# A change to a kernel

A Trainium2 kernel in raw Bass. Each change is traced through the code before it is run; then its result is given, and at the end why.

## The inputs

From the reference program:

~~~python
D_MODEL = 1024
BATCH = 1
SEQ = 256
DEPTH = 2
HEAD_DIM = 64
N_HEADS_A = 4
N_HEADS_B = 4
N_HEADS_C = 4
N_HEADS_D = 4
WA = N_HEADS_A * HEAD_DIM
WB = N_HEADS_B * HEAD_DIM
WC = N_HEADS_C * HEAD_DIM
WD = N_HEADS_D * HEAD_DIM
MIX_WIDTH = WA + WB + WC + WD
DIFF_HALF = HEAD_DIM // 2
Q_BLOCK = 128
MOBA_BLOCK = 256
MOBA_TOPK = 3
DSA_Q_RANK = 128
DSA_KV_RANK = 128
IDX_HEADS = 4
IDX_DIM = 64
DSA_TOPK_MAX = 256
T5_BUCKETS = 32
T5_MAX_DIST = 128
N_BIAS_HEADS = N_HEADS_A + N_HEADS_B + N_HEADS_D
D_FF = 2816
CONV_WIDTH = 3
EPS = 1e-6
NEG = -1e30
SPLIT_SIZES = (WA, WA, WA,
               WB, WB, WB,
               WC, WC, WC, N_HEADS_C, WC,
               DSA_Q_RANK, DSA_KV_RANK, IDX_DIM, IDX_HEADS)
IN_COLS = sum(SPLIT_SIZES)
kernel_name = "hybrid_parallel_heads_diff_moba_fox_dsa_convffn"
_drawn_inputs = setup_inputs
def setup_inputs(seed: int = 0) -> dict:
    key = jax.random.key(seed)
    ks = jax.random.split(key, 20)
    f32 = jnp.float32
    def nrm(k, shape, scale):
        return jax.random.normal(k, shape, f32) * scale
    return {
        "x": nrm(ks[0], (BATCH, SEQ, D_MODEL), 1.0),
        "c": nrm(ks[1], (BATCH, D_MODEL), 1.0),
        "w_ada": nrm(ks[2], (DEPTH, D_MODEL, 6 * D_MODEL), D_MODEL ** -0.5),
        "b_ada": nrm(ks[3], (DEPTH, 6 * D_MODEL), 0.02),
        "norm1_gain": 1.0 + nrm(ks[4], (DEPTH, D_MODEL), 0.02),
        "w_in": nrm(ks[5], (DEPTH, D_MODEL, IN_COLS), D_MODEL ** -0.5),
        "f_bias": 2.0 + nrm(ks[6], (DEPTH, N_HEADS_C), 0.5),
        "diff_lambda": nrm(ks[7], (DEPTH, 4, DIFF_HALF), 0.1),
        "diff_subln_gain": 1.0 + nrm(ks[8], (DEPTH, HEAD_DIM), 0.02),
        "w_dq_up": nrm(ks[9], (DEPTH, DSA_Q_RANK, WD), DSA_Q_RANK ** -0.5),
        "w_didx_q": nrm(ks[10], (DEPTH, DSA_Q_RANK, IDX_HEADS * IDX_DIM), DSA_Q_RANK ** -0.5),
        "w_dkv_up": nrm(ks[11], (DEPTH, DSA_KV_RANK, 2 * WD), DSA_KV_RANK ** -0.5),
        "w_out": nrm(ks[12], (DEPTH, MIX_WIDTH, D_MODEL), MIX_WIDTH ** -0.5),
        "t5_table": nrm(ks[13], (T5_BUCKETS, N_BIAS_HEADS), 0.5),
        "norm2_gain": 1.0 + nrm(ks[14], (DEPTH, D_MODEL), 0.02),
        "w_ffn_up": nrm(ks[15], (DEPTH, D_MODEL, 2 * D_FF), D_MODEL ** -0.5),
        "ffn_conv_w": nrm(ks[16], (DEPTH, CONV_WIDTH, 2 * D_FF), CONV_WIDTH ** -0.5),
        "ffn_conv_b": nrm(ks[17], (DEPTH, 2 * D_FF), 0.02),
        "w_ffn_down": nrm(ks[18], (DEPTH, D_FF, D_MODEL), D_FF ** -0.5),
        "final_gain": 1.0 + nrm(ks[19], (D_MODEL,), 0.02),
    }
def setup_inputs(seed=0):
    import zlib
    import numpy as np
    out = dict(_drawn_inputs(seed))
    spreads = {}
    factors = {'norm1_gain': 4.199,
     'diff_lambda': 3.941,
     'diff_subln_gain': 7.942,
     'norm2_gain': 2.919,
     'ffn_conv_b': 3.515,
     'final_gain': 2.887}
    for name, (base, spread) in spreads.items():
        noise = np.random.default_rng([zlib.crc32(name.encode()), seed]).standard_normal(out[name].shape)
        drawn = base * np.exp(spread * noise) if base else spread * noise
        out[name] = __import__('jax').numpy.asarray(drawn.astype(out[name].dtype))
    for name, factor in factors.items():
        out[name] = (out[name] * factor).astype(out[name].dtype)
    return out
~~~

## The kernel

This version passes the check below. Parts that the changes do not touch are left out, as marked.

~~~python
import math
from contextlib import ExitStack
import concourse.bass as bass
import numpy as np
from concourse import mybir
F32 = mybir.dt.float32
F32R = mybir.dt.float32r
ACT = mybir.ActivationFunctionType
ALU = mybir.AluOpType
AX = mybir.AxisListType
P = 128
EPS = 1e-6
BIG = 1e30
TAKEN = -3e38
D_MODEL, SEQ, DEPTH, D_FF = 1024, 256, 2, 2816
HEAD, HALF, HEADS = 64, 32, 4
GROUP = HEADS * HEAD
KT = D_MODEL // P
TT = SEQ // P
UC = 256
FT = D_FF // P
STEPS = FT // 2
BUCKETS, T5_MAX = 32, 128
TOPK = min(256, SEQ // 4)
C_FC = 9 * GROUP
IN_COLS = C_FC + HEADS + GROUP + 2 * P + HEAD + HEADS
TAIL = IN_COLS - C_FC
T_GC, T_LAT = HEADS, HEADS + GROUP
T_KIDX = T_LAT + 2 * P
T_WIDX = T_KIDX + HEAD
IN_UNITS = [("tail", 512, TAIL - 512), ("tail", 256, 256), ("tail", 0, 256)]
NARROW = TAIL - 512
IN_UNITS += [(what, g, UC) for g in range(3) for what in "qkv"]
NI = len(IN_UNITS)
NO = D_MODEL // UC
PER_LAYER = NI + NO + 3 * STEPS
RAW = 3
MAPS = [(0, h, c) for h in range(4) for c in range(2)] + [(g, h, 0) for g in (1, 2, 3) for h in range(4)]
NM = len(MAPS)
SCALE = [HALF ** -0.5, HEAD ** -0.5, HEAD ** -0.5, HEAD ** -0.5]
# ... lines 41 to 43 left out
VROWS = [64 + 2 * FT, 4 * FT, 2 * FT + KT]
def bucket_rows():
    y = np.arange(384)
    dist = SEQ - 1 - y
    exact = BUCKETS // 2
    d = np.maximum(dist, 0)
    ratio = np.maximum(d, 1).astype(np.float32) / np.float32(exact)
    large = exact + (np.log(ratio) / np.float32(math.log(T5_MAX / exact)) * np.float32(BUCKETS - exact)).astype(np.int32)
    bucket = np.where(d < exact, d, np.minimum(large, BUCKETS - 1))
    rows = np.zeros((BUCKETS + 1, 384), np.float32)
    rows[bucket, y] = dist >= 0
    rows[BUCKETS] = dist < 0
    return rows
NA = 6 * D_MODEL // UC
SETUP_ADA = NA // 3
def mlp_pair(l, j):
    return [("pair", l + 1, 2)] if l + 1 < DEPTH and j == 0 else []
def mlp_ada(l, j):
    first = 4 + 2 * j
    return [("ada", l + 1, u) for u in range(first, first + 2)] if l + 1 < DEPTH and first < NA else []
# ... lines 64 to 78 left out
def layer_schedule(l):
# ... lines 80 to 85 left out
    at = [0]
    def next_sum():
        if len(summed) == 2 or not late:
            s.extend(("column",) + e[1:] for e in summed[:1 if late else 2])
            del summed[:1 if late else 2]
        if late:
            summed.append(late.pop(0))
            s.append(summed[-1])
    def values(ms):
        for m in ms:
            s.append(("values", m))
            if m % 4 == 3:
                s.append(("heads", m // 4))
            if m == 7:
                s.append(("subln", 0))
            if m == 9:
                s.append(("subln_end", 0))
    def maps(n):
        nonlocal scored, turned
        for m in scored:
            s.append(("probs", m))
        values(turned)
        turned = scored
        scored = list(range(at[0], min(at[0] + n, NM)))
        at[0] += len(scored)
        if scored:
            s.append(("scores", scored[0]))
        for m in scored:
            s.append(("softmax", m))
    for k in range(KT):
        s += [("unit", 0, k, k + 1), ("unit", 1, k, k + 1)]
    s += [("evac", 0), ("evac", 1), ("narrow", 0)]
    s += pairs[0:1]
    s += [("flip", 0)] if l == 0 else []
    s += [("split_hi", 3), ("latents_norm", 0), ("split_lo", 3), ("unit", 2, 0, 4)]
    s += [("pair_turn",) + e[1:] for e in pairs[0:1]]
    s += pairs[1:2]
    s += [("unit", 2, 4, KT), ("evac", 2), ("latents", 0)]
    s += [("pair_turn",) + e[1:] for e in pairs[1:2]]
    next_sum()
    s += [("split_hi", 4), ("split_lo", 4)]
    s += [("split_hi", 5), ("split_lo", 5), ("forget", 0)]
    for i in range(3, NI):
        s += [("unit", i, 0, KT), ("evac", i)]
        if i == 3:
            s.append(("latents_up", 0))
        if i == 4:
            s += [("forget_up", 0), ("index", 0), ("index", 1)]
        if i == 5:
            s += [("index", 2), ("index", 3)]
        s.append(("split_hi", i + RAW))
        if i >= 5:
            maps(2)
        next_sum()
        if i != NI - 1:
            s.append(("split_lo", i + RAW))
        if i >= 5:
            s += choose[:2 if i in (6, 7) else 1]
            choose = choose[2 if i in (6, 7) else 1:]
    s.append(("turn", 0))
    maps(2)
    s.append(("split_lo", NI + 2))
    s.append(("unit", NI, 0, 2))
    next_sum()
    s.append(("turn", 1))
    maps(2)
    s += [("unit", NI, 2, 4), ("unit", NI + 1, 0, 4)]
    next_sum()
    maps(2)
    s += [("turn", 2), ("unit", NI + 2, 0, 4)]
    next_sum()
    maps(0)
    s += [("unit", NI, 4, 6)]
    maps(0)
    s += [("unit", NI + 1, 4, 6), ("turn", 3), ("unit", NI + 2, 4, 6)]
    next_sum()
    assert not late and not summed
    if l + 1 < DEPTH:
        s.append(("pair", l + 1, 0))
    for i in range(NI, NI + NO):
        s.append(("unit", i, 6 if i < NI + 3 else 0, KT))
        if i == NI and l + 1 < DEPTH:
            s.append(("pair_turn", l + 1, 0))
        if i + RAW < NI + NO + 2:
            s.append(("split_hi", i + RAW))
        s.append(("resid", i - NI))
        if i > NI:
            s.append(("mean", i - NI - 1))
        if i + RAW < NI + NO + 2:
            s.append(("split_lo", i + RAW))
    s.append(("mean", NO - 1))
    return s
def trunk(nc, x, c, w_ada, b_ada, norm1_gain, w_in, f_bias, diff_lambda, diff_subln_gain, w_dq_up,
          w_didx_q, w_dkv_up, w_out, t5_table, norm2_gain, w_ffn_up, ffn_conv_w, ffn_conv_b,
          w_ffn_down, final_gain, buckets, out):
    DIRECT = direct_units()
    DSLOTS = 3
    direct_at = {u: a for a, u in enumerate(DIRECT)}
    schedules = [layer_schedule(l) for l in range(DEPTH)]
    lam_init = [0.8 - 0.6 * math.exp(-0.3 * l) for l in range(DEPTH)]
    with ExitStack() as ctx:
        def sb(name, shape, dt=F32):
            return ctx.enter_context(nc.sbuf_tensor(name, shape, dt))
        def sem(name):
            return ctx.enter_context(nc.semaphore(name))
        bank = [ctx.enter_context(nc.psum_tensor(f"bank{i}", [P, 512], F32)) for i in range(8)]
# ... lines 192 to 194 left out
        direct = [sb(f"direct{i}", [P, KT * UC]) for i in range(DSLOTS)]
# ... lines 196 to 212 left out
        cond = sb("cond", [P, KT, 32])
# ... lines 214 to 242 left out
        toeplitz = nc.dram_tensor("toeplitz", (3 * HEADS, 384), F32, kind="Internal").ap()
# ... lines 244 to 260 left out
        FLIP_BANKS = [2, 3, 4, 5, 6, 2]
# ... lines 262 to 266 left out
        raw_in = [sem(f"raw_in{i}") for i in range(RAW)]
        direct_in = [sem(f"direct_in{i}") for i in range(DSLOTS)]
        small_in = sem("small_in")
        x_in = sem("x_in")
# ... lines 271 to 274 left out
        bias_in = sem("bias_in")
        flip_ready = sem("flip_ready")
        flip_read = sem("flip_read")
        c_in = sem("c_in")
        c_turned = sem("c_turned")
        table_in = sem("table_in")
        diag_up = sem("diag_up")
        vec_turned = sem("vec_turned")
        x_turned = sem("x_turned")
        cond_ready = sem("cond_ready")
        lam_sem = sem("lam_sem")
        tab_ready = sem("tab_ready")
        lam_exp = sem("lam_exp")
        vec_in = sem("vec_in")
        tap_ready = sem("tap_ready")
        out_part = [sem(f"out_part{t}") for t in range(TT)]
        hi_done = sem("hi_done")
        lo_done = sem("lo_done")
        unit_used = sem("unit_used")
        direct_used = sem("direct_used")
        ada_summed = sem("ada_summed")
        ada_added = sem("ada_added")
        mod_ready = sem("mod_ready")
        mod_done = sem("mod_done")
        ada_rows = sem("ada_rows")
        ada_turned = sem("ada_turned")
        x_new = sem("x_new")
        squares = sem("squares")
        ms_ready = sem("ms_ready")
        ms_inv = sem("ms_inv")
        rooted = sem("rooted")
        diagonal_ready = sem("diagonal_ready")
        rstd_ready = sem("rstd_ready")
        scaled = sem("scaled")
        act_hi_ready = sem("act_hi_ready")
        act_lo_ready = sem("act_lo_ready")
        in_read = sem("in_read")
        narrow_turned = sem("narrow_turned")
        narrow_read = sem("narrow_read")
        lat_root = sem("lat_root")
        lat_ready = sem("lat_ready")
        latT_ready = sem("latT_ready")
        latT_read = sem("latT_read")
# ... lines 318 to 358 left out
        def unit_no(l, i):
            return PER_LAYER * l + i
        def vector_rows(l, t):
            return 2 * FT if (l, t) == (1, 2) else VROWS[t]
        def wait_raw(eng, n):
            eng.wait_ge(raw_in[n % RAW], 16 * (n // RAW + 1))
        def wait_used(eng, a):
            if DIRECT[a][1:] in sum_no and DIRECT[a][0] == "ada":
                eng.wait_ge(ada_summed, sum_no[DIRECT[a][1:]] + 1)
            else:
                eng.wait_ge(direct_used, product_no[DIRECT[a]] + 1)
        def direct_value(a):
            return 16 * sum(3 if DIRECT[b][0] == "dsa" else 1 for b in range(a % DSLOTS, a + 1, DSLOTS))
        def unit_bank(i):
            return bank[i % 2 if i < NI else i - NI]
        def ada_no(l, u):
            return NA * l + u
        def unit_width(i):
            return IN_UNITS[i][2] if i < NI else UC
        def unit_shape(i):
            return KT * unit_width(i)
        pair_no, sum_no = {}, {}
        for u in range(0, SETUP_ADA, 2):
            pair_no[(0, u)] = len(pair_no)
        for l in range(DEPTH):
            for e in schedules[l] + [e for j in range(STEPS) for e in mlp_pair(l, j) + mlp_ada(l, j)]:
                if e[0] == "pair":
                    pair_no[e[1:]] = len(pair_no)
                elif e[0] == "ada":
                    sum_no[e[1:]] = len(sum_no)
        product_no = {}
        for e in DIRECT:
            if e[0] == "dsa" or e[1:] not in sum_no:
                product_no[e] = len(product_no)
        SC = HEADS + NM
        turn_order = []
        for st, i in [e[:2] for e in schedules[0]]:
            if st == "probs":
                turn_order.append(("probs", i))
            elif st == "turn":
                turn_order += [("turn", i, 0)]
        NT = len(turn_order)
        turn_no = {k: n for n, k in enumerate(turn_order)}
        act_frees, dve_frees, freed_by = 0, 0, []
        for n, k in enumerate(turn_order):
            if k[0] == "turn":
                freed_by.append(("lo", k[1]))
            elif n % 2 == 0:
                act_frees += 1
                freed_by.append(("act", act_frees))
            else:
                dve_frees += 1
                freed_by.append(("dve", dve_frees))
        def wait_turned(eng, l, n, slack=0):
            kind, k = freed_by[n]
            if kind == "act":
                eng.wait_ge(pt_act, act_frees * l + k)
            elif kind == "dve":
                eng.wait_ge(pt_dve, dve_frees * l + k)
            else:
                eng.wait_ge(turn_lo, 4 * l + k + 1)
        block = ctx.enter_context(nc.Block())
        @block.sync
        def _(sp):
            def rows(t, first, src, n):
                sp.dma_start(rows_in[first:first + n, :, t, :], src.rearrange("l (r n) -> r l n", n=P)).then_inc(
                    rows_sem[min(t, 1)], 16)
            def load_direct(a):
                kind, l, u = DIRECT[a]
                if a >= DSLOTS:
                    wait_used(sp, a - DSLOTS)
                slot = direct[a % DSLOTS]
                if kind == "ada":
                    sp.dma_start(slot[:, :].rearrange("p (k n) -> p k n", k=KT),
                                 w_ada[l].rearrange("(k p) n -> p k n", p=P)[:, :, u * UC:(u + 1) * UC]).then_inc(
                        direct_in[a % DSLOTS], 16)
                else:
                    sp.dma_start(slot[:, 0:256], w_dq_up[l]).then_inc(direct_in[a % DSLOTS], 16)
                    sp.dma_start(slot[:, 256:512], w_didx_q[l]).then_inc(direct_in[a % DSLOTS], 16)
                    sp.dma_start(slot[:, 512:1024], w_dkv_up[l]).then_inc(direct_in[a % DSLOTS], 16)
            def load_unit(l, i):
                n = unit_no(l, i)
# ... lines 441 to 452 left out
            def load_mlp(l, o, what, j):
                n = unit_no(l, NI + NO + o)
                sp.wait_ge(lo_done, n - RAW + 1)
                dst = raw[n % RAW]
                if what == "down":
                    src = w_ffn_down[l, j * UC:(j + 1) * UC, :].rearrange("(f p) n -> p f n", p=P)
                    dst = dst[:, :].rearrange("p (f n) -> p f n", f=2)
                else:
                    c0 = j * UC + (D_FF if what == "value" else 0)
                    src = w_ffn_up[l].rearrange("(k p) n -> p k n", p=P)[:, :, c0:c0 + UC]
                    dst = dst[:, :].rearrange("p (k n) -> p k n", k=KT)
                sp.dma_start(dst, src).then_inc(raw_in[n % RAW], 16)
# ... lines 465 to 528 left out
            sp.wait_ge(stored, 16 * TT)
        @block.gpsimd
        def _(pool):
            nc.gpsimd.memset(ident[:, :], 0.0)
            nc.gpsimd.memset(reverse[:, :], 0.0)
            nc.gpsimd.memset(upto[:, :], 1.0)
            nc.gpsimd.memset(mean_w[:, :], 1.0 / D_MODEL)
            nc.gpsimd.memset(one[:, :], 1.0)
            nc.gpsimd.memset(minus_half[:, :], -0.5)
            nc.gpsimd.memset(ones[:, :], 1.0)
            nc.gpsimd.memset(half[:, :], 0.5).then_inc(consts, 1)
            pool.wait_ge(consts, 1)
            nc.gpsimd.affine_select(out=ident[:, :], in_=ident[:, :], compare_op=ALU.not_equal, fill=1.0, base=0,
                                    pattern=[[-1, P]], channel_multiplier=1)
            nc.gpsimd.affine_select(out=upto[:, :], in_=upto[:, :], compare_op=ALU.is_ge, fill=0.0, base=0,
                                    pattern=[[1, SEQ]], channel_multiplier=-1).then_inc(consts, 1)
            nc.gpsimd.affine_select(out=reverse[:, :], in_=reverse[:, :], compare_op=ALU.not_equal, fill=1.0,
                                    base=1 - P, pattern=[[1, P]], channel_multiplier=1).then_inc(consts, 1)
            def ada_sum(l, u):
                a, n = direct_at[("ada", l, u)], sum_no[(l, u)]
                w = direct[a % DSLOTS]
                pool.wait_ge(direct_in[a % DSLOTS], direct_value(a))
                nc.gpsimd.tensor_tensor(w[:, :].rearrange("p (k n) -> p k n", k=KT),
                                        w[:, :].rearrange("p (k n) -> p k n", k=KT),
                                        cond[:, :, 0:1].to_broadcast([P, KT, UC]), ALU.mult).then_inc(ada_added, 1)
                for step in range(1, 3):
                    pool.wait_ge(ada_added, 3 * n + step)
                    m = KT * UC >> step
                    nc.gpsimd.tensor_tensor(w[:, 0:m], w[:, 0:m], w[:, m:2 * m], ALU.add).then_inc(ada_added, 1)
                pool.wait_ge(ada_added, 3 * n + 3)
                pool.wait_ge(ada_turned, ada_no(l, u) - 1)
                half = slice((u % 2) * UC, (u % 2 + 1) * UC)
                nc.gpsimd.tensor_tensor(ada_row[:, half], w[:, 0:UC], w[:, UC:2 * UC], ALU.add).then_inc(ada_summed, 1)
            def inverse_root(n):
                pool.wait_ge(ms_inv, n + 1)
                nc.gpsimd.tensor_tensor(root[:, :], root[:, :], minus_half[:, :], ALU.pow).then_inc(rooted, 1)
            inverse_root(0)
            for l in range(DEPTH):
                if l:
                    inverse_root(2 * l)
                for e in schedules[l]:
                    if e[0] == "ada":
                        ada_sum(e[1], e[2])
                    elif e[0] == "latents_norm":
                        pool.wait_ge(lat_inv, l + 1)
                        nc.gpsimd.tensor_tensor(lat_ss[:, :], lat_ss[:, :], half[:, 0:4], ALU.pow).then_inc(lat_root, 1)
                    elif e[0] == "subln":
                        pool.wait_ge(sub_ss, l + 1)
                        nc.gpsimd.tensor_tensor(nrm[:, :], nrm[:, :], half[:, :], ALU.pow).then_inc(sub_root, 1)
                    elif e[0] == "forget":
                        pool.wait_ge(lf_ready, l + 1)
                        nc.gpsimd.tensor_copy(lf_wide, fz[:, 3, :].unsqueeze(2).to_broadcast([P, TT * HEADS, P])).then_inc(
                            lfw_ready, 1)
                    elif e[0] == "choose" and e[1] == 0:
                        pool.wait_ge(idx_acc, 2 * HEADS * (l + 1))
                        nc.gpsimd.affine_select(out=score[:, 0::2, :], in_=score[:, 0::2, :], compare_op=ALU.is_ge,
                                                fill=-BIG, base=0, pattern=[[0, 2], [-1, P]],
                                                channel_multiplier=1).then_inc(score_masked, 1)
                    elif e[0] == "forget_up":
                        for h in range(HEADS):
                            pool.wait_ge(ck_ready, HEADS * l + h + 1)
                            nc.gpsimd.affine_select(out=own_bias[:, h, 0::2, :], in_=own_bias[:, h, 0::2, :],
                                                    compare_op=ALU.is_ge, fill=BIG, base=0,
                                                    pattern=[[0, 2], [-1, P]], channel_multiplier=1).then_inc(
                                own_ready, 1)
                    elif e[0] == "softmax" and MAPS[e[1]][0] == 2:
                        h = MAPS[e[1]][1]
                        pool.wait_ge(chosen, l + 1)
                        if l == 0 and h == 0:
                            pool.wait_ge(flip_read, 6)
                        pool.wait_ge(low_ready, 2 * (NM * l + e[1]) + 2)
                        nc.gpsimd.tensor_tensor(own_bias[:, h, 0, :], score[:, 0, :], bias[:, 2 * HEADS + h, P:2 * P],
                                                ALU.add)
# ... lines 602 to 610 left out
        def _(pe):
            def product3(dst, lhs, rhs, first, last, check=False):
                (lh, ll), (rh, rl) = lhs, rhs
                pe.matmul(dst, lh, rh, start=first, stop=False, skip_group_check=check)
                pe.matmul(dst, lh, rl, start=False, stop=False, skip_group_check=check)
                return pe.matmul(dst, ll, rh, start=False, stop=last, skip_group_check=check)
            def ada(l, u):
                if (l, u) != (0, 0):
                    pe.wait_ge(mod_ready, ada_no(l, u))
                for half in range(2):
                    a = direct_at[("ada", l, u + half)]
                    pe.wait_ge(direct_in[a % DSLOTS], direct_value(a))
                    w = direct[a % DSLOTS][:, :].rearrange("p (k n) -> p k n", k=KT)
                    for i in range(2):
# ... lines 625 to 629 left out
            def ada_turn(l, u):
                pe.wait_ge(ada_rows, pair_no[(l, u)] + 1)
                for ct in range(4):
                    mm = pe.transpose(bank[7][:, ct * P:(ct + 1) * P], ada_row[:, ct * P:(ct + 1) * P], ident[:, :])
                mm.then_inc(ada_turned, 2)
            def ada_columns(l, u, n):
                pe.wait_ge(mod_ready, ada_no(l, u))
                pe.wait_ge(ada_summed, sum_no[(l, u)] + n)
                for ct in range(2 * n):
                    c0 = (u % 2) * UC + ct * P
                    mm = pe.matmul(bank[7][:, ct:ct + 1], ada_row[:, c0:c0 + P], ones[:, 0:1], start=True, stop=True)
                mm.then_inc(ada_turned, n)
                turned[0] = ada_no(l, u + n)
            turned = [SETUP_ADA]
            def mean_of(n, p):
                pe.wait_ge(squares, 4 * n + p + 1)
                if n and p == 0:
                    pe.wait_ge(mod_ready, turned[0])
                for k in (2 * p, 2 * p + 1):
                    for t in range(TT):
                        mm = pe.matmul(bank[7][:, t:t + 1], wide[:, k, t * P:(t + 1) * P], mean_w[:, :],
                                       start=(k == 0 and t == 0), stop=(k == KT - 1), skip_group_check=True)
                if p == KT // 2 - 1:
                    mm.then_inc(ms_ready, 1)
            def spread(n):
                for t in range(TT):
                    pe.wait_ge(diagonal_ready, TT * n + t + 1)
                    mm = pe.matmul(rstd[:, t * P:(t + 1) * P], ones[:, :], diagonal[:, t, :], start=True, stop=True,
                                   skip_group_check=True)
                mm.then_inc(rstd_ready, 1)
            def mean_square(n):
                for p in range(KT // 2):
                    mean_of(n, p)
                spread(n)
            def unit_product(l, i, bk, wait_act=None, k0=0, k1=KT):
# ... lines 665 to 669 left out
                if width < P:
                    for k in range(k0, k1):
                        if wait_act is not None:
                            pe.wait_ge(act_lo_ready, wait_act + k + 1)
                        mm = product3(bk[0:width, 0:SEQ], (wh[:, k, :], wl[:, k, :]), (act_hi[:, k, :], act_lo[:, k, :]),
# ... lines 675 to 677 left out
                for k in range(k0, k1):
                    for t in range(2):
                        if wait_act is not None and t == 0:
                            pe.wait_ge(act_lo_ready, wait_act + k + 1)
                        s = slice(t * P, (t + 1) * P)
# ... lines 683 to 690 left out
            def turn_rows(b, c0, l, t):
                n = vector_rows(l, t)
                return pe.transpose(bank[b][:, c0:c0 + n], rows_in[0:n, l, t, :], ident[0:n, 0:n])
# ... lines 694 to 747 left out
            for l in range(DEPTH):
# ... lines 749 to 751 left out
                for e in schedules[l]:
# ... lines 753 to 802 left out
                    elif st == "latents_up":
                        pe.wait_ge(latT_read, 2 * l + 2)
                        a = direct_at[("dsa", l, 0)]
                        pe.wait_ge(direct_in[a % DSLOTS], direct_value(a))
                        w = direct[a % DSLOTS]
                        for b, c0, src in ((2, 0, 0), (3, 256, 0), (4, 512, 1)):
# ... lines 809 to 878 left out
                def up(j, which):
                    o = 0 if j == 0 and which == 0 else 1 if j == 0 else 3 * j - 1 + which
                    if j > 0:
                        pe.wait_ge(conv_read, 2 * (STEPS * l + j - 1) + which + 1)
                    mm = unit_product(l, NI + NO + o, bank[which], KT * (norm + 1) if j == 0 and which == 0 else None)
                    mm.then_inc(unit_used, 1)
# ... lines 885 to 916 left out
                    for k in range(4):
                        mm = pe.transpose(bank[2 * q + t][:, k * P:(k + 1) * P], final[:, 4 * q + k, t * P:(t + 1) * P],
                                          ident[:, :])
                    mm.then_inc(finT_ready, 1)
        @block.scalar
        def _(act):
            def split_hi(n, width=UC):
                wait_raw(act, n)
                if n >= RAW:
                    act.wait_ge(unit_used, n - RAW + 1)
                nc.scalar.activation(w_hi[n % RAW][:, 0:KT * width], raw[n % RAW][:, 0:KT * width],
                                     ACT.Copy).then_inc(hi_done, 1)
            def squares_of(n):
                for p in range(KT // 2):
                    act.wait_ge(x_new, 4 * n + p + 1)
                    nc.scalar.activation(wide[:, 2 * p:2 * p + 2, :], xT[:, 2 * p:2 * p + 2, :], ACT.Square).then_inc(
                        squares, 1)
            def take_rows(l, u):
                wait_used(act, direct_at[("ada", l, u)])
                wait_used(act, direct_at[("ada", l, u + 1)])
                nc.scalar.activation(ada_row[:, :], bank[7][:, :], ACT.Copy).then_inc(ada_rows, 1)
            def modulated(n, l, shift):
                for k in range(KT):
                    act.wait_ge(scaled, KT * n + k + 1)
                    nc.scalar.activation(act_hi[:, k, :], wide[:, k, :], ACT.Identity,
                                         bias=mod[:, l, shift + k:shift + k + 1]).then_inc(act_hi_ready, 1)
            act.wait_ge(c_turned, 1)
            nc.scalar.activation(cond[:, :, :], bank[0][:, 0:KT].unsqueeze(2).to_broadcast([P, KT, 32]),
                                 ACT.Silu).then_inc(cond_ready, 1)
            act.wait_ge(diag_up, 1)
            nc.scalar.activation(diag[:, :], bank[6][0:3 * HEADS, 0:384], ACT.Copy, scale=-1.0).then_inc(diag_ready, 1)
            act.wait_ge(vec_turned, 1)
            nc.scalar.activation(vec[:, :, 0:VROWS[0]], bank[1][:, 0:DEPTH * P].rearrange(
                "p (l r) -> p l r", l=DEPTH)[:, :, 0:VROWS[0]], ACT.Copy).then_inc(vec_in, 1)
            take_rows(0, 0)
            squares_of(0)
            act.wait_ge(vec_turned, 2)
            for l in range(DEPTH):
                for t in (1, 2):
                    n, c0 = vector_rows(l, t), P * (2 * l + t - 1)
                    nc.scalar.activation(vec[:, l, P * t:P * t + n], bank[0][:, c0:c0 + n], ACT.Copy).then_inc(vec_in, 1)
            take_rows(0, 2)
            take_rows(0, 4)
            act.wait_ge(lam_sem, 1)
            nc.scalar.activation(lam_ex[:, :], lam_ex[:, :], ACT.Exp).then_inc(lam_exp, 1)
            for i in range(2):
                split_hi(i, unit_width(i))
            take_rows(0, 6)
            for l in range(DEPTH):
                if l > 0:
                    squares_of(2 * l)
                modulated(2 * l, l, 0)
                split_hi(unit_no(l, 2), unit_width(2))
                for e in schedules[l]:
                    st, i = e[0], e[1]
                    if st == "split_hi":
                        split_hi(unit_no(l, i), unit_width(i))
                    elif st == "flip":
                        for n, b in enumerate(FLIP_BANKS):
                            act.wait_ge(flip_ready, n + 1)
                            nc.scalar.activation(bias[:, 2 * n:2 * n + 2, :],
                                                 bank[b][:, :].rearrange("p (h k) -> p h k", h=2), ACT.Copy).then_inc(
                                flip_read, 1)
                    elif st == "narrow":
                        act.wait_ge(narrow_turned, l + 1)
                        nc.scalar.activation(tail[:, :, TAIL - NARROW:TAIL], bank[6][:, 0:TT * NARROW].rearrange(
                            "p (t n) -> p t n", t=TT), ACT.Copy).then_inc(narrow_read, 1)
                    elif st == "pair_turn":
                        take_rows(e[1], e[2])
                    elif st == "evac":
                        kind, g, width = IN_UNITS[i]
                        act.wait_ge(unit_used, unit_no(l, i) + 1)
                        src = bank[i % 2][:, 0:2 * width].rearrange("p (t n) -> p t n", t=2)
                        if width < P:
                            nc.scalar.activation(narrow, bank[i % 2][0:width, 0:SEQ], ACT.Copy).then_inc(in_read, 1)
                        elif kind == "tail":
                            nc.scalar.activation(tail[:, :, g:g + width], src, ACT.Copy).then_inc(in_read, 1)
                        elif kind == "v":
                            nc.scalar.activation(v_sb[:, g, :, :], src, ACT.Copy).then_inc(in_read, 1)
                        else:
                            nc.scalar.activation(qkT[:, g, "qk".index(kind), :, :], src, ACT.Copy,
                                                 scale=-SCALE[g] if kind == "q" else 1.0).then_inc(in_read, 1)
                    elif st == "latents_norm":
                        act.wait_ge(narrow_read, l + 1)
                        nc.scalar.activation(ki_twice, tail[:, :, T_KIDX:T_KIDX + HEAD].unsqueeze(2).to_broadcast(
                            [P, TT, 2, HEAD]), ACT.Copy).then_inc(ki_ready, 1)
                    elif st == "latents":
# ... lines 1004 to 1007 left out
                    elif st == "latents_up":
                        two = lambda b: bank[b][:, :].rearrange("p (t n) -> p t n", t=2)
                        act.wait_ge(up_ready, 3 * l + 1)
                        nc.scalar.activation(qkT[:, 3, 0, :, :], two(2), ACT.Copy, scale=-SCALE[3]).then_inc(up_read, 1)
                        act.wait_ge(up_ready, 3 * l + 2)
                        nc.scalar.activation(qiT[:, :, :], two(3), ACT.Copy,
                                             scale=HEAD ** -0.5 * HEADS ** -0.5).then_inc(up_read, 1)
                        act.wait_ge(up_ready, 3 * l + 3)
                        nc.scalar.activation(qkT[:, 3, 1, :, :], two(4), ACT.Copy).then_inc(up_read, 1)
                        wait_used(act, direct_at[("dsa", l, 0)])
                        nc.scalar.activation(v_sb[:, 3, :, :], two(5), ACT.Copy).then_inc(up_read, 1)
                    elif st == "forget":
                        act.wait_ge(fz_ready, 2 * l + 2)
                        nc.scalar.activation(fz[:, 1, :], fz[:, 1, :], ACT.Exp, scale=-1.0).then_inc(fe_ready, 1)
                        nc.scalar.activation(gate_c, gate_c, ACT.Tanh,
                                             scale=0.5).then_inc(gate_exp, 1)
                        act.wait_ge(fe_ready, 2 * l + 1)
                        nc.scalar.activation(fz[:, 1, :], fz[:, 1, :], ACT.Ln, bias=one[:, :]).then_inc(fe_ready, 1)
# ... lines 1026 to 1032 left out
                    elif st == "forget_up":
                        act.wait_ge(cum_ready, 2 * l + 1)
                        nc.scalar.activation(ncq[:, :], bank[7][:, 128:128 + TT * HEADS], ACT.Copy,
                                             scale=-1.0).then_inc(ncq_ready, 1)
                        act.wait_ge(ncq_ready, l + 1)
                        act.wait_ge(cum_ready, 2 * l + 2)
                        for h in range(HEADS):
                            ck = bank[4 + h // 2][:, (h % 2) * SEQ:(h % 2 + 1) * SEQ]
                            nc.scalar.activation(own_bias[:, h, 0, :], ck[:, 0:P], ACT.Identity, bias=ncq[:, h:h + 1])
                            nc.scalar.activation(own_bias[:, h, 1:3, :], ck.rearrange("p (b k) -> p b k", b=2),
                                                 ACT.Identity, bias=ncq[:, HEADS + h:HEADS + h + 1]).then_inc(ck_ready, 1)
                    elif st == "softmax":
                        m = NM * l + i
# ... lines 1046 to 1073 left out
                def last_tap(j, which):
                    o = which if j == 0 else 3 * j - 1 + which
                    act.wait_ge(unit_used, first + o + 1)
                    if j > 0:
                        act.wait_ge(prod_done, STEPS * l + j)
                    for f in range(2):
                        ch = which * FT + 2 * j + f
                        nc.scalar.activation(conv[:, which, f, :], bank[which][:, f * SEQ:(f + 1) * SEQ], ACT.Identity,
                                             scale=vec[:, l, V_W2 + ch:V_W2 + ch + 1],
                                             bias=vec[:, l, V_CB + ch:V_CB + ch + 1]).then_inc(tap_ready, 1)
                for j in range(STEPS):
                    if j < STEPS - 1:
                        split_hi(first + 3 * j + 2)
                    last_tap(j, 0)
                    for e in mlp_pair(l, j):
                        take_rows(e[1], e[2])
                    if j < STEPS - 1:
                        split_hi(first + 3 * j + 3)
                    last_tap(j, 1)
                    act.wait_ge(conv_read, 2 * (STEPS * l + j) + 1)
                    nc.scalar.activation(silu, conv[:, 0, :, :], ACT.Silu).then_inc(silu_ready, 1)
                    split_hi(first + (3 * j + 4 if j < STEPS - 1 else 3 * STEPS - 1))
                    act.wait_ge(prod_done, STEPS * l + j + 1)
                    if j > 0:
                        act.wait_ge(unit_used, first + 3 * j + 2)
                    nc.scalar.activation(mlp_hi[:, :, :], prod, ACT.Copy).then_inc(mlp_hi_ready, 1)
                if l + 1 < DEPTH:
                    for i in range(2):
                        split_hi(unit_no(l + 1, i), unit_width(i))
            squares_of(2 * DEPTH)
            act.wait_ge(rooted, 2 * DEPTH + 1)
            for q in range(2):
                act.wait_ge(finT_ready, 2 * q + 2)
                nc.scalar.activation(x_tok[:, 1, 512 * q:512 * q + 512], bank[2 * q + 1][:, :], ACT.Identity,
                                     scale=root[:, 1:2]).then_inc(out_part[1], 1)
        @block.vector
        def _(dve):
            count = [0]
            def own(ins):
                count[0] += 1
                ins.then_inc(dve_own, 1)
                dve.wait_ge(dve_own, count[0])
            def split_lo(n, width=UC):
                dve.wait_ge(hi_done, n + 1)
                s = slice(0, KT * width)
                nc.vector.tensor_tensor(w_lo[n % RAW][:, s], raw[n % RAW][:, s], w_hi[n % RAW][:, s].bitcast(F32),
                                        ALU.subtract).then_inc(lo_done, 1)
            def mean_plus(n):
                dve.wait_ge(ms_ready, n + 1)
                nc.vector.tensor_scalar(root[:, :], bank[7][:, 0:TT], EPS, None, ALU.add).then_inc(ms_inv, 1)
            def inverse(n):
                mean_plus(n)
                dve.wait_ge(rooted, n + 1)
                for t in range(TT):
                    nc.vector.tensor_scalar(diagonal[:, t, :], ident[:, :], root[:, t:t + 1], None,
                                            ALU.mult).then_inc(diagonal_ready, 1)
            def modulated(n, l, which):
                dve.wait_ge(rstd_ready, n + 1)
                shift = 3 * KT * which
                def low_half(k):
                    dve.wait_ge(act_hi_ready, KT * n + k + 1)
                    nc.vector.scalar_tensor_tensor(act_lo[:, k, :], wide[:, k, :], mod[:, l, shift + k:shift + k + 1],
                                                   act_hi[:, k, :].bitcast(F32), ALU.add, ALU.subtract).then_inc(
                        act_lo_ready, 1)
                for k in range(KT):
                    nc.vector.scalar_tensor_tensor(wide[:, k, :], xT[:, k, :], amp[:, which, k:k + 1], rstd,
                                                   ALU.mult, ALU.mult).then_inc(scaled, 1)
                    if k >= 2:
                        low_half(k - 2)
                low_half(KT - 2)
                low_half(KT - 1)
            def residual(l, gate, p, src):
                for k in range(2):
                    kt = 2 * p + k
                    ins = nc.vector.scalar_tensor_tensor(xT[:, kt, :], src[:, k * SEQ:(k + 1) * SEQ],
                                                         mod[:, l, gate * KT + kt:gate * KT + kt + 1], xT[:, kt, :],
                                                         ALU.mult, ALU.add)
                ins.then_inc(x_new, 1)
            def take_mod(l, u):
                n = ada_no(l, u + 2)
                dve.wait_ge(ada_turned, n)
                s = slice(2 * u, 2 * u + 4)
                nc.vector.tensor_reduce(mod[:, l, s], bank[7][:, :].rearrange("p (c g r) -> p c g r", g=4, r=32)[:, :, :, 0],
                                        AX.X, ALU.add).then_inc(mod_ready, 2)
                dve.wait_ge(mod_ready, n)
                nc.vector.tensor_tensor(mod[:, l, s], mod[:, l, s], vec[:, l, V_BADA + 2 * u:V_BADA + 2 * u + 4],
                                        ALU.add).then_inc(mod_done, 1)
            def take_columns(l, u, n):
                dve.wait_ge(ada_turned, ada_no(l, u + n))
                nc.vector.tensor_tensor(mod[:, l, 2 * u:2 * (u + n)], bank[7][:, 0:2 * n],
                                        vec[:, l, V_BADA + 2 * u:V_BADA + 2 * (u + n)], ALU.add).then_inc(mod_ready, n)
            def wait_mod(n):
                dve.wait_ge(mod_ready, n)
                dve.wait_ge(mod_done, sum(ada_no(*p) < n for p in pair_no))
            def amplitudes(l, which):
                v = V_N2 if which else V_N1
                own(nc.vector.scalar_tensor_tensor(amp[:, which, :], mod[:, l, KT * (3 * which + 1):KT * (3 * which + 2)],
                                                   1.0, vec[:, l, v:v + KT], ALU.add, ALU.mult))
# ... lines 1172 to 1197 left out
            for l in range(DEPTH):
# ... lines 1199 to 1204 left out
                for e in schedules[l]:
# ... lines 1206 to 1232 left out
                    elif st == "forget":
                        dve.wait_ge(in_read, NI * l + 3)
                        own(nc.vector.tensor_tensor(fz[:, 0, :].rearrange("p (t h) -> p t h", t=TT), tail[:, :, 0:HEADS],
                                                    fb[:, l, :].unsqueeze(1).to_broadcast([P, TT, HEADS]), ALU.add))
                        nc.vector.scalar_tensor_tensor(fz[:, 1, :], fz[:, 0, :], -1.0, fz[:, 0, :], ALU.mult, ALU.max).then_inc(fz_ready, 1)
                        nc.vector.tensor_scalar(fz[:, 2, :], fz[:, 0, :], 0.0, None, ALU.min).then_inc(fz_ready, 1)
                        dve.wait_ge(fe_ready, 2 * l + 2)
# ... lines 1240 to 1242 left out
                    elif st == "index":
                        for h in (i,):
# ... lines 1245 to 1247 left out
                            for t, b in ((0, slice(0, 1)), (1, slice(1, 3))):
                                w = tail[:, t, T_WIDX + h:T_WIDX + h + 1]
                                if h == 0:
                                    nc.vector.tensor_scalar(score[:, b, :], relu[0][:, b, :], w, None,
                                                            ALU.mult).then_inc(idx_acc, 1)
                                else:
                                    nc.vector.scalar_tensor_tensor(score[:, b, :], relu[h % 2][:, b, :], w,
                                                                   score[:, b, :], ALU.mult, ALU.add).then_inc(idx_acc, 1)
                    elif st == "choose":
                        if i == 0:
# ... lines 1258 to 1262 left out
                        if i == TOPK // 8 - 1:
                            nc.vector.tensor_scalar(score[:, :, :], score[:, :, :], TAKEN / 2, BIG, ALU.is_gt,
                                                    ALU.mult).then_inc(chosen, 1)
                    elif st == "softmax":
                        g, h, comp = MAPS[i]
# ... lines 1268 to 1293 left out
                    elif st == "heads":
# ... lines 1295 to 1300 left out
                        ins = nc.vector.tensor_tensor(dst, o, r, ALU.mult)
                        ins.then_inc(o_read, 1)
                        if i < 2:
                            dve.wait_ge(o_read, 5 * l + i + 1)
# ... lines 1305 to 1309 left out
                        elif g == 2:
                            dve.wait_ge(o_read, 5 * l + i + 1)
                            nc.vector.tensor_tensor(heads_out[:, 2, :, :], heads_out[:, 2, :, :], gate_c,
                                                    ALU.mult).then_inc(group_ready, 1)
                        else:
                            dve.wait_ge(o_read, 5 * l + i + 1)
# ... lines 1316 to 1323 left out
                    elif st == "subln_end":
# ... lines 1325 to 1328 left out
                        nc.vector.tensor_tensor(a_heads, a_heads, gain64[:, l, :].unsqueeze(1).to_broadcast(
                            [P, TT * HEADS, HEAD]), ALU.mult).then_inc(group_ready, 1)
                    elif st == "turn":
                        n = turn_no[("turn", i, 0)]
# ... lines 1333 to 1346 left out
                def taps(j, which):
                    dve.wait_ge(tap_ready, 4 * (STEPS * l + j) + 2 * which + 2)
                    for tap, lag in ((V_W1, 1), (V_W0, 2)):
                        for f in range(2):
# ... lines 1351 to 1355 left out
                            if lag == 1:
                                ins.then_inc(dve_own, 1)
                                count[0] += 1
                        if lag == 1:
                            dve.wait_ge(dve_own, count[0])
                    ins.then_inc(conv_read, 1)
                for j in range(STEPS):
                    if j < STEPS - 1:
# ... lines 1364 to 1371 left out
                    dve.wait_ge(conv_read, 2 * (STEPS * l + j) + 2)
                    nc.vector.tensor_tensor(prod, silu, conv[:, 1, :, :], ALU.mult).then_inc(prod_done, 1)
                    split_lo(first + (3 * j + 4 if j < STEPS - 1 else 3 * STEPS - 1))
                    dve.wait_ge(mlp_hi_ready, STEPS * l + j + 1)
# ... lines 1376 to 1381 left out
                for p in range(KT // 2):
# ... lines 1383 to 1387 left out
                    if l + 1 == DEPTH:
                        dve.wait_ge(x_new, 4 * 2 * DEPTH + p + 1)
                        for k in (2 * p, 2 * p + 1):
                            nc.vector.tensor_scalar(final[:, k, :], xT[:, k, :], vec[:, 0, V_FIN + k:V_FIN + k + 1], None,
                                                    ALU.mult).then_inc(fin_ready, 1)
                if l + 1 < DEPTH:
                    split_lo(unit_no(l + 1, 1), unit_width(1))
            mean_plus(2 * DEPTH)
            dve.wait_ge(rooted, 2 * DEPTH + 1)
            for q in range(2):
                dve.wait_ge(finT_ready, 2 * q + 1)
                nc.vector.tensor_scalar(x_tok[:, 0, 512 * q:512 * q + 512], bank[2 * q][:, :], root[:, 0:1], None,
                                        ALU.mult).then_inc(out_part[0], 1)
def kernel(**inputs):
    import concourse.bacc as bacc
# ... lines 1403 to 1409 left out
    args = [nc.dram_tensor(n, a.shape, mybir.dt.from_np(a.dtype), kind="ExternalInput").ap() for n, a in arrays.items()]
    args.append(nc.dram_tensor("out_0", (1, SEQ, D_MODEL), F32, kind="ExternalOutput").ap())
# ... lines 1412 to 1415 left out
~~~

## The check

Each version is built for the chip and then run in the instruction-level simulator with its race detector on. The run must end, and the outputs must be finite and agree with the reference within bounds. A version can fail by a data race, a semaphore race, a deadlock, NaN or inf, wrong values, a read of memory that it has not written, or a refusal by the build. The simulator fills memory that was never written with NaN and refuses most reads of bytes that still belong to an earlier tile. The race detector takes semaphore waits and drains, with what follows from them, as order. Queue order serves between TensorE's matmuls and transposes, except in the row-tile case below; on another engine it does not order a compute instruction's write after an earlier compute instruction's read, whatever the distance. It also counts as data races, when nothing orders them, two engines on one PSUM bank and 32-partition quadrant, reads included; two matmuls from different row tiles of one tiling mode into one bank and quadrant; and two Pool instructions in which different Q7 cores both read or both write the same 16 partitions, the cores being counted from each operand's start partition. A wait on an engine's compute instruction covers its earlier compute instructions. Most reads of SBUF or PSUM bytes last written under another tensor's name are refused, padding included.

## Change 1, to the kernel above

~~~diff
--- before.py
+++ after.py
@@ -122,7 +122,6 @@
     s += pairs[1:2]
     s += [("unit", 2, 4, KT), ("evac", 2), ("latents", 0)]
     s += [("pair_turn",) + e[1:] for e in pairs[1:2]]
-    next_sum()
     s += [("split_hi", 4), ("split_lo", 4)]
     s += [("split_hi", 5), ("split_lo", 5), ("forget", 0)]
     for i in range(3, NI):
@@ -136,7 +135,8 @@
         s.append(("split_hi", i + RAW))
         if i >= 5:
             maps(2)
-        next_sum()
+        for n in range(2 if i in (3, 4, 5, 7) else 1 if i < NI - 1 else 0):
+            next_sum()
         if i != NI - 1:
             s.append(("split_lo", i + RAW))
         if i >= 5:
@@ -150,15 +150,12 @@
     s.append(("turn", 1))
     maps(2)
     s += [("unit", NI, 2, 4), ("unit", NI + 1, 0, 4)]
-    next_sum()
     maps(2)
     s += [("turn", 2), ("unit", NI + 2, 0, 4)]
-    next_sum()
     maps(0)
     s += [("unit", NI, 4, 6)]
     maps(0)
     s += [("unit", NI + 1, 4, 6), ("turn", 3), ("unit", NI + 2, 4, 6)]
-    next_sum()
     assert not late and not summed
     if l + 1 < DEPTH:
         s.append(("pair", l + 1, 0))
@@ -293,6 +290,8 @@
         unit_used = sem("unit_used")
         direct_used = sem("direct_used")
         ada_summed = sem("ada_summed")
+        ada_scaled = sem("ada_scaled")
+        pool_scaled = sem("pool_scaled")
         ada_added = sem("ada_added")
         mod_ready = sem("mod_ready")
         mod_done = sem("mod_done")
@@ -386,6 +385,8 @@
                     pair_no[e[1:]] = len(pair_no)
                 elif e[0] == "ada":
                     sum_no[e[1:]] = len(sum_no)
+        scaled_no = {k: n for n, k in enumerate(k for k in sum_no if k[1] % 2)}
+        multiplied_no = {k: n for n, k in enumerate(k for k in sum_no if k not in scaled_no)}
         product_no = {}
         for e in DIRECT:
             if e[0] == "dsa" or e[1:] not in sum_no:
@@ -547,15 +548,20 @@
             def ada_sum(l, u):
                 a, n = direct_at[("ada", l, u)], sum_no[(l, u)]
                 w = direct[a % DSLOTS]
-                pool.wait_ge(direct_in[a % DSLOTS], direct_value(a))
-                nc.gpsimd.tensor_tensor(w[:, :].rearrange("p (k n) -> p k n", k=KT),
-                                        w[:, :].rearrange("p (k n) -> p k n", k=KT),
-                                        cond[:, :, 0:1].to_broadcast([P, KT, UC]), ALU.mult).then_inc(ada_added, 1)
+                if (l, u) in scaled_no:
+                    pool.wait_ge(ada_scaled, scaled_no[(l, u)] + 1)
+                else:
+                    pool.wait_ge(direct_in[a % DSLOTS], direct_value(a))
+                    nc.gpsimd.tensor_tensor(w[:, :].rearrange("p (k n) -> p k n", k=KT),
+                                            w[:, :].rearrange("p (k n) -> p k n", k=KT),
+                                            cond[:, :, 0:1].to_broadcast([P, KT, UC]), ALU.mult).then_inc(pool_scaled, 1)
+                    pool.wait_ge(pool_scaled, multiplied_no[(l, u)] + 1)
                 for step in range(1, 3):
-                    pool.wait_ge(ada_added, 3 * n + step)
+                    if step > 1:
+                        pool.wait_ge(ada_added, 2 * n + step - 1)
                     m = KT * UC >> step
                     nc.gpsimd.tensor_tensor(w[:, 0:m], w[:, 0:m], w[:, m:2 * m], ALU.add).then_inc(ada_added, 1)
-                pool.wait_ge(ada_added, 3 * n + 3)
+                pool.wait_ge(ada_added, 2 * n + 2)
                 pool.wait_ge(ada_turned, ada_no(l, u) - 1)
                 half = slice((u % 2) * UC, (u % 2 + 1) * UC)
                 nc.gpsimd.tensor_tensor(ada_row[:, half], w[:, 0:UC], w[:, UC:2 * UC], ALU.add).then_inc(ada_summed, 1)
@@ -935,6 +941,14 @@
                 wait_used(act, direct_at[("ada", l, u)])
                 wait_used(act, direct_at[("ada", l, u + 1)])
                 nc.scalar.activation(ada_row[:, :], bank[7][:, :], ACT.Copy).then_inc(ada_rows, 1)
+            def ada_scale(l, u):
+                a = direct_at[("ada", l, u)]
+                w = direct[a % DSLOTS]
+                act.wait_ge(direct_in[a % DSLOTS], direct_value(a))
+                for k in range(KT):
+                    ins = nc.scalar.activation(w[:, k * UC:(k + 1) * UC], w[:, k * UC:(k + 1) * UC], ACT.Identity,
+                                               scale=cond[:, k, 0:1])
+                ins.then_inc(ada_scaled, 1)
             def modulated(n, l, shift):
                 for k in range(KT):
                     act.wait_ge(scaled, KT * n + k + 1)
@@ -977,6 +991,9 @@
                             nc.scalar.activation(bias[:, 2 * n:2 * n + 2, :],
                                                  bank[b][:, :].rearrange("p (h k) -> p h k", h=2), ACT.Copy).then_inc(
                                 flip_read, 1)
+                    elif st == "ada":
+                        if e[1:] in scaled_no:
+                            ada_scale(e[1], e[2])
                     elif st == "narrow":
                         act.wait_ge(narrow_turned, l + 1)
                         nc.scalar.activation(tail[:, :, TAIL - NARROW:TAIL], bank[6][:, 0:TT * NARROW].rearrange(
@@ -1097,6 +1114,9 @@
                     if j > 0:
                         act.wait_ge(unit_used, first + 3 * j + 2)
                     nc.scalar.activation(mlp_hi[:, :, :], prod, ACT.Copy).then_inc(mlp_hi_ready, 1)
+                    for e in mlp_ada(l, j):
+                        if e[1:] in scaled_no:
+                            ada_scale(e[1], e[2])
                 if l + 1 < DEPTH:
                     for i in range(2):
                         split_hi(unit_no(l + 1, i), unit_width(i))
~~~

### Trace

1. The diff, hunk by hunk.
   - `layer_schedule`: the `next_sum()` before the unit loop goes. In the loop it runs twice for i in (3,4,5,7), once for 6, 8, 9, 10, and not at 11. Three later calls go, and the one after `("unit", NI, 0, 2)` stays.
   - Two semaphores: `ada_scaled`, `pool_scaled`.
   - Two index maps over `sum_no`: `scaled_no` (odd u) and `multiplied_no` (even u).
   - Pool `ada_sum`: odd units skip the multiply; `ada_added` goes from three to two increments per sum.
   - ACT `ada_scale`: eight in-place Identity activations on `direct[a % 3]`, each with `cond[:, k, 0:1]` as scale.
   - ACT calls it at schedule event `ada`, and after `mlp_hi` in each MLP step.

2. Does `assert not late and not summed` still hold? NI = 3 + 9 = 12. The calls were 1 + 9 + 4 = 14. They are now 4·2 + 4 = 12 in the loop, plus 1, giving 13. With L late units, calls 1..L each append one, and calls 3..L each emit one column; call L+1 finds `late` empty and emits the last two. So L + 1 calls are needed. The definitions of `late` and `pairs` are left out. NA = 24 and SETUP_ADA = 8 leave 16 units for layer 0, and only `pairs[0:1]` and `pairs[1:2]` are used, so units 8..11 go as two pairs and 12..23 are late: L = 12. A larger even L of 14 would have needed 15 calls, which the earlier code did not have. 13 calls are exactly enough. For layer 1, `mlp_ada` covers 4..23 at j = 0..9 and the pairs cover 0..3, so nothing is late there.

3. New order by hand. i=3: ada12, ada13. i=4: column12, ada14, column13, ada15. i=5: column14, ada16, column15, ada17. i=6: column16, ada18. i=7: columns 17, 18 and adas 19, 20. i=8, 9, 10: adas 21, 22, 23 with columns 19, 20, 21. At `("unit", NI, 0, 2)`: columns 22 and 23. Units stay in ascending order on every engine.

4. Counts on `ada_added`. For n = 0: step 1 takes it to 1; step 2 waits `2 * n + step - 1` = 1, then takes it to 2; the last add waits 2. For n = 5: waits 11 and 12, with the previous sums having made 10. For the last n = 31 (12 late + 20 MLP sums): 63 and 64. These agree with two increments per sum. Only Pool increments this semaphore, each time after waiting for the preceding stage.

5. Does the first add see the multiplied tile? Even units: `pool.wait_ge(pool_scaled, multiplied_no[(l, u)] + 1)` follows the single multiply. Unit 12 gives 1, unit 14 gives 2, and (1,4) gives 7. Odd units: `ada_scaled` reaches 1 at 13, 6 at 23 and 7 at (1,5). ACT walks `schedules[0]` and then `mlp_ada(0, j)`, the order in which `sum_no` was filled, so the indices match. Eight activations cover `k * UC` for k = 0..7, all 2048 columns; the increment is on the last, and a wait on it covers the earlier seven.

6. Slot hazards. `ada_scale` waits `direct_in[a % DSLOTS] >= direct_value(a)`, so the DMA has landed with its full count. The next DMA into that slot waits through `wait_used`, which for these units is `ada_summed`; that increment is on Pool's last add, itself behind `ada_scaled`. ACT's writes therefore precede the reload, and no later increment of that `direct_in` can arrive before ACT has passed its wait. Each activation's output equals its own input range, and the eight ranges are disjoint.

7. Who orders `cond` before ACT reads it as a scale pointer? ACT wrote it with `.then_inc(cond_ready, 1)` and does not wait on that itself. The Trainium skill's ScalarE and VectorE pages (VectorE: DVE Perf Modes) warn that a ScalarE result used as the next operand needs more than queue order. Here `take_rows(0, 0)` calls `wait_used`, which waits on `direct_used` from PE's setup product. That product multiplies by the conditioning values; its lines in `ada` are partly left out. Its completion can only follow a PE wait on `cond`'s production. ACT also passes several such waits before the first scale. The order follows transitively.

8. Operand legality. `w` and `cond` are F32 in SBUF; the scale is `[P, 1]`; bias is the default, as in the final `x_tok` Identity activation. The Trainium skill, "ScalarE: Activation LUTs", allows a per-partition pointer scale and computes `func(scale * in + bias)` in fp32, so the product matches Pool's up to rounding. The new storage is two semaphores; no buffer grows.

9. `ada_row` overwrite. Sum u waits `ada_turned >= ada_no(l, u) - 1`. For 12 that is 11, and the pair turns, in steps of 2, bring it to 12. For 13 it is 12, also already met. For 14 it is 13, made by column12, which reads the same half. For 15 it is 14, made by column13. Two sums in one trip do not overwrite an unread half.

10. Bank 7. `ada_columns` waits `mod_ready >= ada_no(l, u)`, so column13 at i=4 waits until DVE's `take_columns` has read column12's output. Does column12 now come nearer ACT's `ncq` read of `bank[7][:, 128:...]`? It was emitted at i=4 after `forget_up` before (12 before the loop, 13 at i=3) and still is. Column13 follows column12 on the same PE queue, so it inherits whatever order holds there. The PE lines for `forget_up` are left out.

11. Can Pool, PE, DVE and ACT cycle? Column13 on PE needs sum 13, which needs ACT's scale at i=3, earlier in every stream. Sum 14 needs column12, just before it. Pool's `forget_up` wait on `ck_ready` needs ACT at i=4, after ACT's scale of 13. Pool's first group-2 softmax is map 12, scored at i=11. Its `chosen` wait needs choose 7: choose runs 1, 2, 2, 1, 1, 1 over i = 5..10, so it ends at i=10. All late sums also end at i=10. No forward dependency appears.

12. ACT now blocks on a DMA. Unit 13's load waits for the use of the entry three places earlier, and likewise for later ones. The places in `DIRECT` and SP's issue order are left out. `dsa` may stand before or after unit 12: with three slots its predecessor is a unit 9..12 or so, and sum 12 has no dependence on `latents_up`, so neither order cycles by itself. Whether SP puts a `load_unit` that needs a later `split_lo` ahead of a direct load cannot be read; this is the residual risk.

13. MLP trips. At step j ACT scales unit 5+2j after issuing `mlp_hi`, so PE's down product and DVE's low half for j are not held by it. Middle trip j=5: unit 15; its slot predecessor three places back is unit 12 if these entries are adjacent, summed at the previous trip but one in numbering (j=4). Last trip j=9: unit 23. At j=10 the list is empty. ACT's next split is in step j+1; only an SP load needing that split ahead of the direct load would close a cycle, and those SP lines are left out.

14. Weighing. No printed line gives a race, a miscount or an illegal operand. The riskiest new access is ACT's in-place write of `direct`, closed by `direct_in` before it and by `pool.wait_ge(ada_scaled, scaled_no[(l, u)] + 1)` after it. A deadlock through SP's unseen order is the main alternative. The forecast is a pass.

Verdict before the run: it passes the check (chance of passing: 77 in 100).

### Result

The version passed the check.

## Why change 1 passed

A near version failed with a data race:

~~~text
RaceCondition: Single-core race (core 0)
READ(direct1) without proper synchronization with prior op WRITE(direct1) which is Pool instruction #20, but this READ is only synchronized with Pool instructions through #18.
Prior Instruction I-395 :  PL TensorTensor wait:S[direct_in1]>=80 out=[dt.float32@direct1_set:[[2048, 128], [1, 2048]]] in=[dt.float32@direct1_set:[[2048, 128], [1, 2048]], dt.float32@cond_set:[[256, 128], [32, 8], [0, 256]]] op=AluOpType.mult  update:S[pool_scaled]++1
[cut]
~~~

From that version to this one:

~~~diff
--- before.py
+++ after.py
@@ -993,5 +993,6 @@
                                 flip_read, 1)
                     elif st == "ada":
-                        ada_scale(e[1], e[2])
+                        if e[1:] in scaled_no:
+                            ada_scale(e[1], e[2])
                     elif st == "narrow":
                         act.wait_ge(narrow_turned, l + 1)
~~~

The easiest place to break is the split of the multiply between Pool and ACT. Pool multiplies even units itself and only waits `ada_scaled` for units in `scaled_no`. ACT must therefore stay off the even units, and the line that ensures it is `if e[1:] in scaled_no:` before `ada_scale(e[1], e[2])` in the schedule branch.

The near version lacks that line. For an even unit both engines wait only on `direct_in`, then both read and write the same slot. The message names Pool's I-395, a multiply on `direct1` with `update:S[pool_scaled]++1`, that is, the even-unit branch, against an unordered read; the reader is cut off, but the two versions differ only in ACT's call of `ada_scale`, so it is ACT's activation on the even unit. `direct_in1>=80` is the fifth load of that slot, place 13, so the unit is 12, the first late one.

Not shown by the message, since the run stops at the race: that version would also scale even units twice, and its extra `ada_scaled` increments would meet the waits of odd units early. With the guard, ACT's write to an odd unit's slot follows the DMA's full count, and Pool's add follows `pool.wait_ge(ada_scaled, scaled_no[(l, u)] + 1)`. The deciding rule is the check's: two accesses by different engines to the same bytes, at least one a write, need an order that follows from semaphore waits or drains.

On a chip. No chip run of this version is shown, and a pass in the simulator leaves that open.

The trace in hindsight. The forecast was right. Steps 5 and 6 decided it, though neither quotes the guard that keeps ACT off even units. Step 1 leaves it out too: ACT does not call `ada_scale` at every `ada` event or in every MLP step, but only for units in `scaled_no`.

Step 7 is false in "ScalarE and VectorE pages ... warn": only the VectorE page carries that warning, and it is for an accumulator output used as the next `scale`.

Step 13 is false in "the previous trip but one": unit 12 is summed at j=4, the trip just before j=5.

Step 2 inferred 12 late units from left-out definitions; steps 7, 10, 12 and 13 rest on left-out PE or SP lines. The pass settles the doubts of steps 12 and 13 about SP's load order in the simulator. The near run's 80 implies that `dsa` stands before unit 12 in `DIRECT`.

To carry over. When part of an in-place step moves to another engine, check that both engines choose their items by the same test, so that each buffer is changed by exactly one and the completion counts match the items.
